# A change to a kernel

A Trainium2 kernel in raw Bass. Each change is traced through the code before it is run; then its result is given, and at the end why.

## The inputs

From the reference program:

~~~python
D_MODEL = 1024
BATCH = 1
SEQ = 128
DEPTH = 2
DEC_BATCH = 1
DEC_SEQ = 512
PAST_LEN = 128
GRID_W = 64
Q_BLOCK = 128
ROPE_THETA = 10000.0
DIFF_HEADS = 4
DIFF_HEAD_DIM = 64
DIFF_V_DIM = 2 * DIFF_HEAD_DIM
DIFF_QK_WIDTH = DIFF_HEADS * 2 * DIFF_HEAD_DIM
DIFF_WIDTH = DIFF_HEADS * DIFF_V_DIM
GQA_HEADS = 8
GQA_KV_HEADS = 2
GQA_HEAD_DIM = 64
GQA_GROUP = GQA_HEADS // GQA_KV_HEADS
GQA_WIDTH = GQA_HEADS * GQA_HEAD_DIM
GQA_KV_WIDTH = GQA_KV_HEADS * GQA_HEAD_DIM
FOURIER_GROUPS = 4
FOURIER_GROUP_DIM = 128
FOURIER_WIDTH = FOURIER_GROUPS * FOURIER_GROUP_DIM
N_BRANCH = 3
BRANCH_WIDTH = 512
IN_SIZES = (DIFF_QK_WIDTH, DIFF_QK_WIDTH, DIFF_WIDTH, GQA_WIDTH, GQA_KV_WIDTH, GQA_KV_WIDTH,
            FOURIER_WIDTH, N_BRANCH * D_MODEL)
IN_COLS = sum(IN_SIZES)
PEER_HEADS = 8
PEER_KEYS = 128
PEER_EXPERTS = PEER_KEYS * PEER_KEYS
PEER_QUERY_DIM = 128
PEER_HALF = PEER_QUERY_DIM // 2
PEER_TOPK = 16
PEER_CHUNK = 128
DEEPNORM_ALPHA = (2 * DEPTH) ** 0.25
def setup_inputs(seed: int = 0) -> dict:
    key = jax.random.key(seed)
    ks = jax.random.split(key, 24)
    def nrm(k, shape, scale):
        return jax.random.normal(k, shape, jnp.float32) * scale
    d = D_MODEL
    return {
        'x_prompt': nrm(ks[0], (BATCH, SEQ, d), 1.0),
        'x_sample': nrm(ks[1], (DEC_BATCH, DEC_SEQ, d), 1.0),
        'cache_diff_k': nrm(ks[2], (DEC_BATCH, DEPTH, PAST_LEN, DIFF_HEADS, 2 * DIFF_HEAD_DIM), 1.0),
        'cache_diff_v': nrm(ks[3], (DEC_BATCH, DEPTH, PAST_LEN, DIFF_HEADS, DIFF_V_DIM), 1.0),
        'cache_gqa_k': nrm(ks[4], (DEC_BATCH, DEPTH, PAST_LEN, GQA_KV_HEADS, GQA_HEAD_DIM), 1.0),
        'cache_gqa_v': nrm(ks[5], (DEC_BATCH, DEPTH, PAST_LEN, GQA_KV_HEADS, GQA_HEAD_DIM), 1.0),
        'c': nrm(ks[6], (DEC_BATCH, d), 1.0),
        'c_ctx': nrm(ks[7], (d,), 1.0),
        'w_mod': nrm(ks[8], (DEPTH, d, 6 * d), 0.5 * d ** -0.5),
        'b_mod': nrm(ks[9], (DEPTH, 6 * d), 0.01),
        'w_in': nrm(ks[10], (DEPTH, d, IN_COLS), d ** -0.5),
        'diff_lam': nrm(ks[11], (DEPTH, 4, DIFF_HEAD_DIM), 0.1),
        'diff_norm_g': 1.0 + nrm(ks[12], (DEPTH, DIFF_V_DIM), 0.01),
        'q_norm_g': 1.0 + nrm(ks[13], (DEPTH, GQA_HEAD_DIM), 0.01),
        'k_norm_g': 1.0 + nrm(ks[14], (DEPTH, GQA_HEAD_DIM), 0.01),
        'w_branch': nrm(ks[15], (DEPTH, N_BRANCH, BRANCH_WIDTH, d), DEEPNORM_BETA * BRANCH_WIDTH ** -0.5),
        'w_out': nrm(ks[16], (DEPTH, d, d), DEEPNORM_BETA * d ** -0.5),
        'ln_g': 1.0 + nrm(ks[17], (DEPTH, 2, d), 0.01),
        'ln_b': nrm(ks[18], (DEPTH, 2, d), 0.01),
        'peer_wq': nrm(ks[19], (DEPTH, d, PEER_HEADS * PEER_QUERY_DIM), d ** -0.5),
        'peer_subkeys': nrm(ks[20], (DEPTH, PEER_HEADS, 2, PEER_KEYS, PEER_HALF), PEER_HALF ** -0.5),
        'peer_u': nrm(ks[21], (DEPTH, PEER_EXPERTS, d), d ** -0.5),
        'peer_v': nrm(ks[22], (DEPTH, PEER_EXPERTS, d), DEEPNORM_BETA),
    }
def setup_inputs(seed=0):
    import zlib
    import numpy as np
    out = dict(_drawn_inputs(seed))
    spreads = {}
    factors = {'cache_diff_k': 7.599,
     'cache_diff_v': 7.265,
     'cache_gqa_k': 8.0,
     'cache_gqa_v': 8.0,
     'b_mod': 3.993,
     'diff_lam': 8.0,
     'diff_norm_g': 8.0,
     'q_norm_g': 8.0,
     'k_norm_g': 5.68}
    for name, (base, spread) in spreads.items():
        noise = np.random.default_rng([zlib.crc32(name.encode()), seed]).standard_normal(out[name].shape)
        drawn = base * np.exp(spread * noise) if base else spread * noise
        out[name] = __import__('jax').numpy.asarray(drawn.astype(out[name].dtype))
    for name, factor in factors.items():
        out[name] = (out[name] * factor).astype(out[name].dtype)
    return out
~~~

## The kernel

This version passes the check below. Parts that the changes do not touch are left out, as marked.

~~~python
from contextlib import ExitStack
import concourse.bass as bass
from concourse import mybir
from concourse.alu_op_type import AluOpType as ALU
F32 = mybir.dt.float32
F32R = mybir.dt.float32r
U32 = mybir.dt.uint32
ACT = mybir.ActivationFunctionType
AX = mybir.AxisListType
P = 128
D = 1024
KC = D // P
LAYERS = 2
NT = 5
T = NT * P
TH = T // 2
# ... lines 17 to 19 left out
ALPHA = float((2 * LAYERS) ** 0.25)
# ... lines 21 to 23 left out
RING = 4
SLOT = 2048
MOD1, GQ, KV, DQ, DK, DV, FZ, DFT, MOD2 = 0, 8, 10, 11, 13, 15, 17, 19, 21
MERGE, OUT, SUB, WQA, WQB, PEER = 37, 55, 59, 60, 64, 68
NB = KEYS // 2
PER_LAYER = PEER + 2 * NB
POSITION = [n % RING for n in range(WQA)] + [(n - WQA) % 3 for n in range(WQA, PEER)] \
    + [n % RING for n in range(PEER, PER_LAYER)]
FILLS = [POSITION.count(p) for p in range(RING)]
N_STD = 6
# ... lines 34 to 40 stand in the diff
UNITS = 8
N_UNIT = NT * UNITS
TURN_GROUPS = 12
N_T = NT * TURN_GROUPS
# ... lines 45 to 52 left out
N_SPLIT = 2 * NB
N_V = 10 * NB
PARAM_DMAS = 4
C_ID, C_IOTA, C_COS, C_SIN, C_NSIN, C_ROPEC, C_ROPES, C_ONE, C_LAM = 0, 128, 256, 384, 512, 640, 768, 896, 1024
# ... lines 57 to 63 stand in the diff
        def sem(name):
            return ctx.enter_context(nc.semaphore(name))
        slab_floats = 53200
        slab_at = -(-nc.sbuf_base // 32) * 32
        ctx.enter_context(nc.sbuf_tensor("slab", [P, slab_floats], F32))
        def at(name, shape, offset, dt=F32):
            size = 1
            for s in shape:
                size *= s
            assert offset + size <= slab_floats, (name, offset, size)
            t = nc.alloc_sbuf_tensor_at(name, [P] + list(shape), dt, offset=slab_at + 4 * offset)
            return t, offset + -(-size // 8) * 8
# ... lines 76 to 80 left out
        cnd, o = at("cnd", [KC, 2], o)
        cnds, o = at("cnds", [KC, 2], o)
        stats, o = at("stats", [NT, 2, 6], o)
        mv, o = at("mv", [NT, 2], o)
        var, o = at("var", [64], o)
        std, o = at("std", [64], o)
        rstd, o = at("rstd", [64], o)
# ... lines 88 to 90 left out
        rsum, o = at("rsum", [2, 2], o)
        rinv, o = at("rinv", [4, 2], o)
        rneg, o = at("rneg", [2], o)
        ring_at = o
# ... lines 95 to 105 stand in the diff
        q_at = o
        qT, o = at("qT", [8, T], o)
        k_at = o
        kT, o = at("kT", [5, 768], o)
        V, o = at("V", [6, 640], o)
        f_at = o
        fT, o = at("fT", [4, T], o)
        ck_at = o
        ckb, _ = at("ckb", [640], ck_at)
        qcur, o = at("qcur", [8, P], ck_at)
        tmp_at = o
        lamp, _ = at("lamp", [2, 64], tmp_at + 4096)
# ... lines 118 to 123 stand in the diff
        pT, t = at("pT", [2, 2, 5, P], t)
        o = t
        mhi, t = at("mhi", [2, SLOT], ck_at, F32R)
        assert t <= tmp_at + 3840
        sg, t = at("sg", [2, T], tmp_at + 3840 + 2 * D)
        mtmp, t = at("mtmp", [T], t)
        otmp, t = at("otmp", [2, 256], t)
        oall, _ = at("oall", [NT, D], z_at)
# ... lines 132 to 138 stand in the diff
        mT_hi, _ = at("mT_hi", [KC, T], q_at, F32R)
        gate1, _ = at("gate1", [2, D], tmp_at + 3840)
        mrow, _ = at("mrow", [1024], slab_floats - 1024)
        o = arena
        stg, o = at("stg", [2, NB, 2, 64], o)
        xn2, _ = at("xn2", [2, D], arena)
        qT2, o = at("qT2", [8, T], o)
        ohA, _ = at("ohA", [4, 4, P], o)
        work, o = at("work", [16, P], o)
        ohE, _ = at("ohE", [2, 4, P], o)
        ohB, _ = at("ohB", [2, 4, P], o + 1024)
        cand, o = at("cand", [8, 256], o)
        score, o = at("score", [16, P], o)
        qcur2, _ = at("qcur2", [8, P], ring_at + POSITION[SUB] * SLOT + 1024)
# ... lines 153 to 173 left out
        lnr2, _ = at("lnr2", [2, D], hi_at)
# ... lines 175 to 178 left out
        PS = ctx.enter_context(nc.psum_tensor("PS", [P, 8 * 512], F32))
        def bank(b, a=0, e=512):
            return PS[:, b * 512 + a:b * 512 + e]
        def two_banks(b, n):
            return PS[:, b * 512:(b + 2) * 512].rearrange("p (b n) -> p b n", b=2)[:, :, 0:n]
        slot_full = [sem(f"slot_full{i}") for i in range(RING)]
# ... lines 185 to 198 left out
        row_ready = sem("row_ready")
        var_ready = sem("var_ready")
        std_ready = sem("std_ready")
        xn_ready = sem("xn_ready")
        xT_full = sem("xT_full")
        hT_ready = sem("hT_ready")
        z_full = sem("z_full")
# ... lines 206 to 222 left out
        pT_ready = sem("pT_ready")
        o_full = sem("o_full")
        o_ready = sem("o_ready")
# ... lines 226 to 233 stand in the diff
        mT_lo_ready = sem("mT_lo_ready")
        mg_full = sem("mg_full")
        sg_ready = sem("sg_ready")
        mg_done = sem("mg_done")
        out_full = sem("out_full")
        out_done = sem("out_done")
# ... lines 240 to 265 left out
        layer_done = sem("layer_done")
        y_stored = sem("y_stored")
        block = ctx.enter_context(nc.Block())
        def wait_slot(eng, l, n, extra=0):
            p = POSITION[n]
            eng.wait_ge(slot_full[p], 16 * (l * FILLS[p] + POSITION[:n].count(p) + 1 + extra))
# ... lines 272 to 292 left out
        def _(sp):
            def load(l, n):
                sp.dma_start(ring[:, POSITION[n], :],
                             weights[bass.ds(l * PER_LAYER + n, 1)].rearrange("o p f -> (o p) f")
                             ).then_inc(slot_full[POSITION[n]], 16)
            with sp.Fori(0, LAYERS) as l:
# ... lines 299 to 309 left out
                with sp.Fori(0, NB // 2 - 2) as i:
                    for u in range(4):
# ... lines 312 to 316 left out
                        sp.dma_start(ring[:, (RING + 1 + u) % RING, :],
                                     weights[bass.ds(l * PER_LAYER + i * 4 + (PEER + RING + 1 + u), 1)]
                                     .rearrange("o p f -> (o p) f")
                                     ).then_inc(slot_full[(RING + 1 + u) % RING], 16)
                for s in range(2 * NB - 3, 2 * NB):
                    old = s - RING
# ... lines 323 to 327 left out
            sp.wait_ge(layer_done, LAYERS)
# ... lines 329 to 331 left out
        def _(pool):
            pool.dma_start(const[:, :], consts).then_inc(setup, 16)
            pool.dma_start(x[:, :, :], x_in.rearrange("t p d -> p t d")).then_inc(setup, 16)
            pool.dma_start(cnd[:, :, :], cond.rearrange("p (k s) -> p k s", s=2)).then_inc(setup, 16)
            with pool.Fori(0, LAYERS) as l:
                def one(ap):
                    return ap[bass.ds(l, 1)]
                pool.wait_ge(layer_free, l + 1)
                pool.dma_start(bc[:, :], one(bcol).rearrange("o p n -> (o p) n")).then_inc(params, 16)
# ... lines 341 to 346 stand in the diff
                pool.dma_start(one(new_dk).rearrange("o p n -> (o p) n"), z[:, 0, 0, :]).then_inc(kv_stored, 16)
                pool.dma_start(one(new_dv).rearrange("o p n -> (o p) n"), V[:, 0, 0:512]).then_inc(kv_stored, 16)
                pool.dma_start(one(new_gv).rearrange("o p n -> (o p) n"), V[:, 0, 512:640]).then_inc(kv_stored, 16)
# ... lines 350 to 355 stand in the diff
                        g = idxT[:, 2, bass.ds(i * 16 + 4 * u, 4)].unsqueeze(2).broadcast_to([P, 4, P])
                        nc.gpsimd.tensor_tensor(ohB[:, u % 2, :, :], ohE[:, u % 2, :, :], g, ALU.mult).then_inc(oh_ready, 1)
                    for u in range(4):
# ... lines 359 to 367 left out
                def load_g(b, u):
                    pool.dma_start(G[:, u, :, :, :].rearrange("p g j t -> p (g j t)"),
                                   gate_matrix[bass.ds(b, 1)].rearrange("o p n -> (o p) n")
# ... lines 371 to 378 left out
                pool.dma_start(lnr2[:, :, :], lnrows[bass.ds(l * 2 + 1, 1)].rearrange("o a n -> (o a n)")
                               .partition_broadcast(P)).then_inc(ln2_rows, 16)
            pool.wait_ge(kv_stored, 64 * LAYERS)
        @block.tensor
        def _(pe):
            mm = nc.tensor.matmul
            def group(out, pairs):
                for n, (a, b) in enumerate(pairs):
                    last = mm(out, a, b, start=(n == 0), stop=(n == len(pairs) - 1))
                return last
            def turn(out, in_):
                return nc.tensor.transpose(out, in_, ident)
            with pe.Fori(0, LAYERS) as l:
                def three(out, a_hi, a_lo, b_hi, b_lo, first, final):
                    mm(out, a_hi, b_hi, start=first, stop=False)
                    mm(out, a_hi, b_lo, start=False, stop=False)
                    return mm(out, a_lo, b_hi, start=False, stop=final)
                def modulation(slot, out, extra=0):
                    wait_slot(pe, l, slot, extra)
                    w = ring[:, slot % RING, :].rearrange("p (k n) -> p k n", k=KC)
                    group(out, [(cnds[:, c, :], w[:, c, :]) for c in range(KC)]).then_inc(mod_full, 1)
# ... lines 400 to 408 left out
                for n in range(2):
                    mod_columns(layer_at(l, N_COL, n + 1), bank(0, 16 * n, 16 * n + 16))
                def ln_turn(part, src):
                    for t in range(NT):
                        pe.wait_ge(xn_ready, layer_at(l, 10, 5 * part + t + 1))
                        for h in range(2):
                            j = 10 * part + 2 * t + h
                            if 2 * t + h >= 4:
                                pe.wait_ge(hT_ready, layer_at(l, N_HT, j - 3))
                            for c in range(4):
                                last = turn(bank(4 + j % 4, c * P, c * P + P), src[:, t % 2, (4 * h + c) * P:(4 * h + c + 1) * P])
                            last.then_inc(xT_full, 1)
# ... lines 421 to 434 stand in the diff
                    if j >= 2:
                        pe.wait_ge(tr_ready, layer_at(l, N_TR, j - 1))
                    for c, a in enumerate(ins):
                        last = turn(bank(4 + j % 2, c * P, c * P + P), a)
# ... lines 439 to 462 left out
                pe.wait_ge(z_ready, layer_at(l, N_Z, N_Z))
# ... lines 464 to 498 left out
                def attend(t, nk):
# ... lines 500 to 521 left out
                    def turn_probs(u, m):
# ... lines 523 to 526 left out
                        src = wd[:, u % 2, :] if u < 4 else prob[:, u % 2, m, :]
# ... lines 528 to 544 left out
                    if nk == 5:
                        for k in range(4):
                            modulation(MOD2 + k, PS[0:2, 1536 + 256 * k:1792 + 256 * k], t - 1)
                        mod_columns(l * N_COL + t + 2, bank(6, 0, 16))
# ... lines 549 to 559 left out
                for w in range(2):
                    pe.wait_ge(diag_ready, layer_at(l, 2, w + 1))
                    for s in range(2):
                        for h in range(2):
                            last = mm(bank(4 * w + 2 * s + h), const[:, C_ONE:C_ONE + P], diag[:, w, s, 4 * h:4 * h + 4, :],
                                      start=True, stop=True)
                    last.then_inc(row_full, 1)
                pe.wait_ge(row_ready, layer_at(l, 2, 2))
                pe.wait_ge(dn_ready, l + 1)
                for t in range(NT):
                    for h in range(2):
                        j = 2 * t + h
                        if j >= 4:
                            pe.wait_ge(br_ready, layer_at(l, N_BR, j - 3))
                        for c in range(4):
# ... lines 575 to 581 stand in the diff
                        wb = ring[:, (slot + 1) % RING, :].rearrange("p (c n) -> p c n", c=4)
                        for dc in range(4):
                            j = 8 * n + 4 * half + dc
                            g = j // 2
                            if dc % 2 == 0:
                                pe.wait_ge(mlo_ready, layer_at(l, N_MSPLIT, g + 1))
                            wg_hi = mhi[:, g % 2, :].rearrange("p (c n) -> p c n", c=KC)
                            wg_lo = ring_lo[:, split_slot(g) % RING, :].rearrange("p (c n) -> p c n", c=KC)
# ... lines 590 to 593 left out
                            for th in range(2):
                                ts = slice(th * TH, th * TH + TH)
                                for c in range(KC):
                                    three(bank(b + 2 + th, 0, TH), wg_hi[:, c, g0:g0 + P], wg_lo[:, c, g0:g0 + P],
                                          h_hi[:, c, ts], hT_lo[:, c, ts], c == 0, c == KC - 1)
                            if dc == 0:
                                wait_slot(pe, l, slot + 1)
                            for th in range(2):
                                ts = slice(th * TH, th * TH + TH)
                                src = [fT[:, c, ts] if n == 2 else brT[:, 4 * n + c, ts] for c in range(4)]
                                last = group(bank(b + th, 0, TH),
                                             [(wb[:, c, dc * P:dc * P + P], src[c]) for c in range(4)])
                            last.then_inc(mg_full, 1)
                pe.wait_ge(mT_lo_ready, layer_at(l, KC, KC))
                for k in range(4):
                    pe.wait_ge(mlo_ready, layer_at(l, N_MSPLIT, 12 + k + 1))
                    w_hi = mhi[:, k % 2, :].rearrange("p (c n) -> p c n", c=KC)
                    w_lo = ring_lo[:, (OUT + k) % RING, :].rearrange("p (c n) -> p c n", c=KC)
                    for t in range(NT):
                        j = 5 * k + t
                        if j >= 4:
                            pe.wait_ge(out_done, layer_at(l, N_OUT, j - 3))
# ... lines 616 to 668 left out
                def up(b, s, wait_gelu=True):
                    uh = ring_hi[:, s, :].rearrange("p (c j n) -> p c j n", c=KC, j=2)
                    ul = ring_lo[:, s, :].rearrange("p (c j n) -> p c j n", c=KC, j=2)
                    for j in range(2):
                        if wait_gelu:
                            pe.wait_ge(gelu_ready, l * (2 * NB) + b * 2 + (j - 1))
                        for c in range(KC):
                            for th in range(2):
                                ts = slice(th * TH, th * TH + TH)
# ... lines 678 to 696 left out
                up(0, PEER % RING, wait_gelu=False)
# ... lines 698 to 721 left out
        def _(act):
# ... lines 723 to 726 left out
            nc.scalar.copy(used, const[:, 0:1]).then_inc(tile_expanded, 1)
            with act.Fori(0, LAYERS) as l:
# ... lines 729 to 731 left out
                def modulate(part):
                    for t in range(NT):
                        s = 0 if t == 0 else 1
                        for h in range(2):
                            j = 10 * part + 2 * t + h
                            act.wait_ge(xT_full, layer_at(l, N_HT, j + 1))
                            for c in range(4):
                                k = 4 * h + c
                                q = 24 * part + k
# ... lines 741 to 746 stand in the diff
                        act.wait_ge(col_full, n)
                    nc.scalar.copy(mrow[0:2, :], src).then_inc(mrow_ready, 1)
                for n in range(2):
                    mod_rows(layer_at(l, N_MOD, 4 * n + 4), layer_at(l, N_COL, n) if n else None, PS[0:2, 1024 * n:1024 * n + 1024])
# ... lines 751 to 757 stand in the diff
                        j = 5 * k + t
                        act.wait_ge(z_full, layer_at(l, N_Z, j + 1))
                        src = bank(j % 4, 0, 256)
                        if k < 2:
                            dst = z[:, 0, t, :].rearrange("p (c v d) -> p c v d", c=4, v=2)[:, :, k, :]
                            last = nc.scalar.copy(dst, src.rearrange("p (c d) -> p c d", c=4))
                        elif k == 2:
                            nc.scalar.copy(zk[:, t, :], src[:, 0:P])
                            last = nc.scalar.copy(V[:, t, 512:640], src[:, P:256])
                        else:
                            n = (k - 3) // 2
                            cols = slice(256 * ((k - 3) % 2), 256 * ((k - 3) % 2) + 256)
# ... lines 770 to 775 stand in the diff
                    act.wait_ge(tr_full, layer_at(l, N_TR, j + 1))
                    src = bank(4 + j % 2, 0, n * P)
                    if dst.ndim == 3:
                        src = src.rearrange("p (c n) -> p c n", c=n)
                    nc.scalar.copy(dst, src).then_inc(tr_ready, 1)
# ... lines 781 to 804 left out
                def dft_out2(k):
                    act.wait_ge(f2_full, layer_at(l, N_F, k + 1))
                    src = bank(6 + k % 2)
                    if k == 0:
                        nc.scalar.copy(fT[:, :, 0:P], src.rearrange("p (g n) -> p g n", g=4)).then_inc(f2_ready, 1)
                    else:
                        nc.scalar.copy(fT[:, k - 1, P:T], src).then_inc(f2_ready, 1)
# ... lines 812 to 816 left out
                def attend(t, nk):
# ... lines 818 to 820 left out
                    cols = slice(0, P) if nk == 1 else bass.ds(t * P, P)
                    nc.scalar.copy(qcur[:, :, :], qT[:, :, cols]).then_inc(qcur_ready, 1)
# ... lines 823 to 831 left out
                    def probs_out(u, m):
# ... lines 833 to 836 left out
                        if nk == 1:
                            nc.scalar.copy(pT[:, u % 2, m, 0, :], four[:, 0:P]).then_inc(pT_ready, 1)
                        else:
                            nc.scalar.copy(pT[:, u % 2, m, 0:4, :].rearrange("p k n -> p (k n)"), four)
                            nc.scalar.copy(pT[:, u % 2, m, 4, :], fifth).then_inc(pT_ready, 1)
# ... lines 842 to 850 left out
                attend(0, 1)
                with act.Fori(1, NT) as t:
                    attend(t, 5)
                for w, dst in enumerate((gate1, gate2)):
                    act.wait_ge(row_full, layer_at(l, 2, w + 1))
# ... lines 856 to 862 stand in the diff
                        act.wait_ge(br_full, layer_at(l, N_BR, j + 1))
                        nc.scalar.copy(brT[:, 4 * h:4 * h + 4, t * P:t * P + P],
                                       bank(j % 4).rearrange("p (c n) -> p c n", c=4)).then_inc(br_ready, 1)
                def slot_hi(g):
                    wait_slot(act, l, split_slot(g))
                    nc.scalar.copy(mhi[:, g % 2, :], ring[:, split_slot(g) % RING, :]).then_inc(mhi_ready, 1)
                def merged_hi(c):
                    act.wait_ge(mg_done, layer_at(l, N_MG, 16 + c + 1))
                    nc.scalar.copy(mT_hi[:, c, :], mT[:, c, :]).then_inc(mT_hi_ready, 1)
# ... lines 872 to 891 left out
                for j in range(4):
                    act.wait_ge(q_full, layer_at(l, N_Q, j + 1))
                    nc.scalar.copy(qT2[:, 2 * j:2 * j + 2, 0:P],
                                   bank(4 + j, 0, 256).rearrange("p (h n) -> p h n", h=2)).then_inc(q_ready, 1)
                act.drain()
                def query_tile(t):
                    cols = slice(t * P, t * P + P) if isinstance(t, int) else bass.ds(t * P, P)
                    nc.scalar.copy(qcur2[:, :, :], qT2[:, :, cols]).then_inc(qcur2_ready, 1)
                def copy_scores(t):
                    act.wait_ge(sc_full, l * NT + t + 1)
                    nc.scalar.copy(score[:, :, :].rearrange("p s n -> p (s n)"), PS[:, 0:2048]).then_inc(score_ready, 1)
                def expand_tile(t, first=False, final=False):
# ... lines 904 to 908 left out
                    nc.scalar.copy(idxT[:, :, :].rearrange("p a n -> p (a n)"), bank(4, 0, 3 * P)).then_inc(idxT_ready, 1)
                    if not final:
                        copy_scores(t + 1)
                    for half in range(2):
# ... lines 913 to 915 left out
                        with act.Fori(0, 4) as i:
                            for u in range(4):
                                act.wait_ge(quad_full, l * N_QUAD + t * QUADS + i * 4 + (16 * half + u + 1))
                                nc.scalar.copy(st[:, :, bass.ds(i * 16 + 4 * u, 4)],
                                               bank(4 + u).rearrange("p (t j) -> p j t", t=4)).then_inc(quad_ready, 1)
# ... lines 921 to 925 left out
                    nc.scalar.copy(used, const[:, 0:1]).then_inc(tile_expanded, 1)
# ... lines 927 to 929 left out
                for j in range(4, N_Q):
                    act.wait_ge(q_full, layer_at(l, N_Q, j + 1))
                    nc.scalar.copy(qT2[:, j - 4, P:T], bank(4 + j % 4)).then_inc(q_ready, 1)
# ... lines 933 to 939 left out
                nc.scalar.copy(hT_hi[:, :, :], hT[:, :, :]).then_inc(hhi_ready, 1)
                def split_hi(s, n):
                    act.wait_ge(slot_full[s], 16 * (l * FILLS[s] + n + (POSITION[:PEER].count(s) + 1)))
                    nc.scalar.copy(ring_hi[:, s, :], ring[:, s, :]).then_inc(hi_ready, 1)
# ... lines 944 to 954 left out
                with act.Fori(0, NB // 2 - 1) as i:
                    for u in range(2):
                        gelu(i * 2 + (u + 1), 0)
                        s = (3 + 2 * u) % RING
                        split_hi(s, i + (3 + 2 * u) // RING)
                        gelu(i * 2 + (u + 1), 1)
                        s = (4 + 2 * u) % RING
                        split_hi(s, i + (4 + 2 * u) // RING)
# ... lines 963 to 967 left out
        def _(dve):
            tt, ts_, copy = nc.vector.tensor_tensor, nc.vector.tensor_scalar, nc.vector.tensor_copy
            stt = nc.vector.scalar_tensor_tensor
            reduce = nc.vector.tensor_reduce
            dve.wait_ge(setup, 48)
            nc.vector.memset(lamw[:, 10:11], 0.0).then_inc(ring_free, 1)
            copy(lamw[:, 8:10], const[:, 0:2]).then_inc(layer_free, 1)
# ... lines 975 to 991 stand in the diff
                    for t in range(NT):
                        if t >= 2:
# ... lines 994 to 1006 stand in the diff
                    tt(x[:, :, :], x[:, :, :], g, ALU.mult)
                    dve.drain()
                    last = tt(x[:, :, :], x[:, :, :], b, ALU.add)
                    return last
                dve.wait_ge(params, layer_at(l, 16 * PARAM_DMAS, 16 * PARAM_DMAS))
                lv = row[:, 0:256].rearrange("p (a b d) -> p a b d", a=2, b=2)
                tt(lamp[:, :, :], lv[:, :, 0, :], lv[:, :, 1, :], ALU.mult)
                dve.drain()
                reduce(lamw[:, 0:2], lamp[:, :, :], AX.X, ALU.add).then_inc(lam_sum, 1)
                dve.wait_ge(lam_exp, l + 1)
                tt(lamw[:, 4:5], lamw[:, 2:3], lamw[:, 3:4], ALU.subtract)
                copy(lamw[:, 6:7], const[:, bass.ds(l * 2 + (C_LAM + 1), 1)])
                dve.drain()
                tt(lamw[:, 4:5], lamw[:, 4:5], const[:, bass.ds(l * 2 + C_LAM, 1)], ALU.add)
                dve.drain()
                ts_(lamw[:, 5:6], lamw[:, 4:5], -1.0, None, ALU.mult)
                dve.wait_ge(col_full, layer_at(l, N_COL, 2))
                cols = PS[:, 0:64].rearrange("p (q s) -> p q s", s=2)
                tt(modc[:, 0:8, :], cols[:, 0:8, :], bc[:, 0:8].unsqueeze(2).broadcast_to([P, 8, 2]), ALU.add)
# ... lines 1026 to 1031 stand in the diff
                    c = ropec.unsqueeze(2).broadcast_to([P, 4, heads, 32])
                    s = ropes.unsqueeze(2).broadcast_to([P, 4, heads, 32])
                    r = [rot[:, n, 0:4 * heads * 32].rearrange("p (t h f) -> p t h f", t=4, h=heads) for n in range(4)]
                    tt(r[0], xe, c, ALU.mult)
                    tt(r[1], xo, s, ALU.mult)
                    tt(r[2], xe, s, ALU.mult)
                    tt(r[3], xo, c, ALU.mult)
                    dve.drain()
                    tt(xe, r[0], r[1], ALU.subtract)
                    return tt(xo, r[2], r[3], ALU.add)
                gq = z[:, 0, :, :].rearrange("p t (h d) -> p (t h) d", d=64)
                gk = zk[:, :, :].rearrange("p t (h d) -> p (t h) d", d=64)
                dve.wait_ge(z_ready, layer_at(l, N_Z, 15))
                for v, n0, n in ((gq, 0, 40), (gk, 40, 10)):
                    tmp = sq[:, 0:64 * n].rearrange("p (n d) -> p n d", d=64)
                    tt(tmp, v, v, ALU.mult)
                    dve.drain()
                    reduce(var[:, n0:n0 + n], tmp, AX.X, ALU.add)
                    dve.drain()
                ts_(var[:, 0:50], var[:, 0:50], 1.0 / 64, EPS, ALU.mult, ALU.add).then_inc(var_ready, 1)
                root_wait(1)
                nc.vector.reciprocal(rstd[:, 0:50], std[:, 0:50])
                dve.drain()
                for v, n0, n, g0 in ((gq, 0, 40, 256), (gk, 40, 10, 320)):
                    tt(v, v, rstd[:, n0:n0 + n].unsqueeze(2).broadcast_to([P, n, 64]), ALU.mult)
                    dve.drain()
                    tt(v, v, row[:, g0:g0 + 64].unsqueeze(1).broadcast_to([P, n, 64]), ALU.mult)
# ... lines 1059 to 1062 left out
                for buf, done in ((1, 25), (0, 35)):
                    dve.drain()
                    dve.wait_ge(z_ready, layer_at(l, N_Z, done))
# ... lines 1066 to 1068 left out
                def attend(t, nk):
# ... lines 1070 to 1073 left out
                    def maxima(u):
# ... lines 1075 to 1079 left out
                        ts_(nbias[:, u % 2, :], smx[:, u % 2, :], -SCALE, None, ALU.mult).then_inc(mx_ready, 1)
                    def weights_of(u):
# ... lines 1082 to 1094 left out
                        stt(wd[:, b, 0:w], prob[:, b, 0, 0:w], rinv[:, u % 4, 0:1], prob[:, b, 1, 0:w],
                            ALU.mult, ALU.add).then_inc(w_ready, 1)
# ... lines 1097 to 1122 left out
                for w, q in ((0, 16), (1, 40)):
                    for s in range(2):
                        last = tt(diag[:, w, s, :, :], ident.unsqueeze(1).broadcast_to([P, KC, P]),
                                  modc[:, q:q + 8, s:s + 1].broadcast_to([P, KC, P]), ALU.mult)
                    last.then_inc(diag_ready, 1)
                ts_(modc[:, 32:40, :], modc[:, 32:40, :], 1.0, None, ALU.add).then_inc(mod_ready, 1)
                dv4 = oall[:, :, 0:512].rearrange("p t (h d) -> p t h d", d=P)
                s4 = sq[:, :].rearrange("p (t h d) -> p t h d", t=NT, h=4)
                tt(s4, dv4, dv4, ALU.mult)
                dve.drain()
                reduce(var[:, 0:20], sq[:, :].rearrange("p (n d) -> p n d", d=P), AX.X, ALU.add)
                dve.drain()
                ts_(var[:, 0:20], var[:, 0:20], 1.0 / P, EPS, ALU.mult, ALU.add).then_inc(var_ready, 1)
                root_wait(2)
                nc.vector.reciprocal(rstd[:, 0:20], std[:, 0:20])
                dve.drain()
                ts_(rstd[:, 0:20], rstd[:, 0:20], lamw[:, 6:7], None, ALU.mult)
                dve.drain()
                tt(dv4, dv4, rstd[:, 0:20].rearrange("p (t h) -> p t h", t=NT).unsqueeze(3).broadcast_to([P, NT, 4, P]),
                   ALU.mult)
# ... lines 1143 to 1150 stand in the diff
                    tt(ring_lo[:, p, :], ring[:, p, :], mhi[:, g % 2, :].bitcast(F32), ALU.subtract).then_inc(mlo_ready, 1)
                def merged_lo(c):
                    dve.wait_ge(mT_hi_ready, layer_at(l, KC, c + 1))
                    tt(mT_lo[:, c, :], mT[:, c, :], mT_hi[:, c, :].bitcast(F32), ALU.subtract).then_inc(mT_lo_ready, 1)
                slot_lo(0)
                slot_lo(1)
                for j in range(N_MG):
# ... lines 1158 to 1163 left out
                    if n == 0:
                        tt(m, two_banks(b, TH), s, ALU.mult).then_inc(mg_done, 1)
                    else:
                        tt(tm, two_banks(b, TH), s, ALU.mult)
                        dve.drain()
                        tt(m, m, tm, ALU.add).then_inc(mg_done, 1)
                        dve.drain()
                    if j % 2:
                        slot_lo(j // 2 + 2)
                    if j >= 18:
# ... lines 1174 to 1179 stand in the diff
                    cols = slice(256 * k, 256 * k + 256)
# ... lines 1181 to 1192 stand in the diff
                with dve.Fori(0, NT) as t:
                    dve.wait_ge(score_ready, l * NT + t + 1)
                    nc.vector.memset(pm[:, :], 0.0)
                    for s in range(16):
# ... lines 1197 to 1210 left out
                    tt(c4, sv[:, 0:8, :].unsqueeze(3).broadcast_to([P, 8, TOPK, TOPK]),
                       sv[:, 8:16, :].unsqueeze(2).broadcast_to([P, 8, TOPK, TOPK]), ALU.add)
                    dve.drain()
                    copy(sif[:, :, :], si[:, :, :])
# ... lines 1215 to 1229 left out
                    tt(pv[:, :, :], pv[:, :, :], pm[:, 8:16].unsqueeze(2).broadcast_to([P, 8, TOPK]),
                       ALU.subtract).then_inc(best_ready, 1)
# ... lines 1232 to 1252 left out
                    tt(idx[:, 2, :].rearrange("p (h k) -> p h k", h=8), pw[:, :, :],
                       pm[:, 8:16].unsqueeze(2).broadcast_to([P, 8, TOPK]), ALU.mult).then_inc(idx_ready, 1)
# ... lines 1255 to 1273 left out
                tt(hT_lo[:, :, :], hT[:, :, :], hT_hi[:, :, :].bitcast(F32), ALU.subtract).then_inc(hlo_ready, 1)
                def split_lo(s, n):
                    dve.wait_ge(hi_ready, l * N_SPLIT + n + 1)
                    tt(ring_lo[:, s, :], ring[:, s, :], ring_hi[:, s, :].bitcast(F32), ALU.subtract).then_inc(split_ready, 1)
                def weigh(b, j, u, gcount):
# ... lines 1279 to 1286 left out
                    tt(W_lo[:, u, j, :], wtmp[:, :], W_hi[:, u, j, :].bitcast(F32), ALU.subtract).then_inc(W_ready, 1)
                    dve.drain()
                def add_up(b, n0, n1, par):
                    for n in range(n0, n1):
# ... lines 1291 to 1293 left out
                        tt(a, a, bank(4 + (10 * par + n) % 4), ALU.add).then_inc(v_done, 1)
# ... lines 1295 to 1298 left out
                with dve.Fori(0, NB // 2 - 1) as i:
                    for u in range(2):
# ... lines 1301 to 1303 left out
                        split_lo((3 + 2 * u) % RING, i * 4 + (3 + 2 * u))
                        weigh(i * 2 + (u + 1), 1, v, gc)
                        add_up(i * 2 + u, 0, 5, u)
                        split_lo((4 + 2 * u) % RING, i * 4 + (4 + 2 * u))
# ... lines 1308 to 1315 left out
                for t in range(NT):
                    tt(acc[:, t, :], acc[:, t, :], gate2[:, 0 if t == 0 else 1, :], ALU.mult)
                dve.drain()
                stt(x[:, :, :].rearrange("p t d -> p (t d)"), x[:, :, :].rearrange("p t d -> p (t d)"), ALPHA,
# ... lines 1320 to 1326 stand in the diff
    f = np.float64
    n = np.arange(P)
    ang = 2 * np.pi * ((n[:, None] * n[None, :]) % P) / P
# ... lines 1330 to 1336 left out
    for layer in range(LAYERS):
# ... lines 1338 to 1344 left out
    dft = [(g(ang) / np.sqrt(f(4 * P))).astype(np.float32).reshape(4, P, 4 * P).transpose(1, 0, 2).reshape(P, SLOT)
           for g in (np.cos, np.sin)]
    return table, dft
def weight_stream(np, w_mod, w_in, w_branch, w_out, peer_wq, peer_subkeys, peer_u, peer_v, dft):
    out = np.zeros((LAYERS, PER_LAYER, P, SLOT), np.float32)
    def columns(w, c0, width=256):
        return w[:, c0:c0 + width].reshape(-1, P, width).transpose(1, 0, 2).reshape(P, -1)
    for l in range(LAYERS):
# ... lines 1353 to 1356 left out
        for k, c0 in enumerate(starts):
            s[GQ + k] = columns(w_in[l], c0)
        s[DFT], s[DFT + 1] = dft
        for n in range(3):
            for half in range(2):
                slot = MERGE + 6 * n + 3 * half
                s[slot + 1] = columns(w_branch[l, n], 512 * half, 512)
                for g in range(2):
                    s[slot + 2 * g] = columns(w_in[l], 2816 + n * D + 512 * half + 256 * g)
# ... lines 1366 to 1369 left out
        u = peer_u[l].reshape(P, NB, 2, KC, P).transpose(1, 4, 3, 2, 0).reshape(NB, P, SLOT)
        v = peer_v[l].reshape(P, NB, 2, D).transpose(1, 0, 2, 3).reshape(NB, P, SLOT)
# ... lines 1372 to 1375 left out
    return out.reshape(LAYERS * PER_LAYER, P, SLOT)
def build(nc):
    def dram(name, shape, kind):
        return nc.dram_tensor(name, shape, F32, kind=kind).ap()
    ins = {n: dram(n, s, "ExternalInput") for n, s in (
        ("weights", (LAYERS * PER_LAYER, P, SLOT)), ("consts", (P, NCONST)), ("x_in", (NT, P, D)),
        ("cond", (P, 2 * KC)), ("bcol", (LAYERS, P, 48)), ("rows", (LAYERS, 512)),
        ("lnrows", (LAYERS * 2, 2, D)), ("cache_k", (LAYERS, P, 640)), ("cache_v", (LAYERS, P, 640)))}
    outs = {n: dram(n, s, "ExternalOutput") for n, s in (
# ... lines 1385 to 1391 stand in the diff
    rows = np.concatenate([i["diff_lam"].reshape(LAYERS, 256), i["q_norm_g"], i["k_norm_g"], i["diff_norm_g"]], 1)
    b = i["b_mod"]
    return {
        "weights": weight_stream(np, i["w_mod"], i["w_in"], i["w_branch"], i["w_out"], i["peer_wq"],
                                 i["peer_subkeys"], i["peer_u"], i["peer_v"], dft),
        "consts": table,
        "x_in": np.concatenate([i["x_prompt"].reshape(1, P, D), i["x_sample"].reshape(4, P, D)], 0),
        "cond": c(np.stack([i["c_ctx"], i["c"][0]], -1).reshape(KC, P, 2).transpose(1, 0, 2).reshape(P, 2 * KC)),
        "bcol": c(b.reshape(LAYERS, 48, P).transpose(0, 2, 1)),
        "rows": rows,
        "lnrows": c(np.stack([i["ln_g"], i["ln_b"]], 2).reshape(LAYERS * 2, 2, D)),
        "cache_k": np.concatenate([i["cache_diff_k"][0].reshape(LAYERS, P, 512),
                                   i["cache_gqa_k"][0].reshape(LAYERS, P, P)], -1),
        "cache_v": np.concatenate([i["cache_diff_v"][0].reshape(LAYERS, P, 512),
                                   i["cache_gqa_v"][0].reshape(LAYERS, P, P)], -1),
    }
def kernel(**inputs):
# ... lines 1409 to 1416 left out
    return (y[0:1], y[1:].reshape(1, 512, D),
            r["new_dk"].reshape(1, LAYERS, P, 4, P), r["new_dv"].reshape(1, LAYERS, P, 4, P),
            r["new_gk"].reshape(1, LAYERS, P, 2, 64), r["new_gv"].reshape(1, LAYERS, P, 2, 64))
~~~

## The check

Each version is built for the chip and then run in the instruction-level simulator with its race detector on. The run must end, and the outputs must be finite and agree with the reference within bounds. A version can fail by a data race, a semaphore race, a deadlock, NaN or inf, wrong values, a read of memory that it has not written, or a refusal by the build. The simulator fills memory that was never written with NaN and refuses most reads of bytes that still belong to an earlier tile.

## Change 1, to the kernel above

~~~diff
--- before.py
+++ after.py
@@ -34,7 +34,8 @@
 N_MOD = 24
 N_COL = 6
 N_HT = 20
-N_Z = 55
+N_IN = 11
+N_Z = 5 * N_IN
 N_BLK = 4
 N_TR = 18
 N_F = 5
@@ -57,7 +58,7 @@
 NCONST = 1028
 def layer_at(l, per_layer, n):
     return l * per_layer + n
-def trunk(nc, weights, consts, x_in, cond, bcol, rows, lnrows, cache_k, cache_v,
+def trunk(nc, weights, consts, x_in, cond, bcol, rows, lnrows, cache_k, cache_v, x_wait,
           y, new_dk, new_dv, new_gk, new_gv, gate_matrix):
     ctx = ExitStack()
     with ctx:
@@ -95,11 +96,13 @@
         ring, o = at("ring", [RING, SLOT], o)
         ht_at = o
         hT, o = at("hT", [KC, T], o)
+        x_at = o
         x, o = at("x", [NT, D], o)
         gate2, o = at("gate2", [2, D], o)
         arena = o
         ring_lo, _ = at("ring_lo", [RING, SLOT], ring_at, F32R)
         hT_lo, _ = at("hT_lo", [KC, T], ht_at, F32R)
+        h_hi, _ = at("h_hi", [KC, T], x_at, F32R)
         z_at = o
         z, o = at("z", [2, NT, 512], o)
         zk, o = at("zk", [NT, P], o)
@@ -118,6 +121,8 @@
         xn, _ = at("xn", [2, D], tmp_at)
         sq, _ = at("sq", [2560], tmp_at)
         rot, _ = at("rot", [4, 1024], tmp_at)
+        in_hi = [at("in_hi0", [SLOT], f_at, F32R)[0],
+                 at("in_hi1", [SLOT], tmp_at + 4224, F32R)[0]]
         acs, _ = at("acs", [2, 2, 512], tmp_at)
         prob, t = at("prob", [2, 2, 640], tmp_at)
         wd, t = at("wd", [2, 640], t)
@@ -132,7 +137,7 @@
         mT, _ = at("mT", [KC, T], z_at)
         brT, _ = at("brT", [8, T], q_at)
         diag, t = at("diag", [2, 2, KC, P], k_at)
-        h_hi, t = at("h_hi", [KC, T], k_at, F32R)
+        x_mix, t = at("x_mix", [NT, D], k_at)
         lnr, t = at("lnr", [2, D], t)
         assert t <= f_at
         mT_lo, _ = at("mT_lo", [KC, T], z_at, F32R)
@@ -226,8 +231,12 @@
         dn_ready = sem("dn_ready")
         br_full = sem("br_full")
         br_ready = sem("br_ready")
-        hm_hi = sem("hm_hi")
-        hm_lo = sem("hm_lo")
+        x_away = sem("x_away")
+        x_back = sem("x_back")
+        h_hi_ready = sem("h_hi_ready")
+        h_lo_ready = sem("h_lo_ready")
+        in_hi_ready = sem("in_hi_ready")
+        in_lo_ready = sem("in_lo_ready")
         mhi_ready = sem("mhi_ready")
         mlo_ready = sem("mlo_ready")
         mT_hi_ready = sem("mT_hi_ready")
@@ -341,6 +350,12 @@
                 pool.dma_start(row[:, :], one(rows).rearrange("o n -> (o n)").partition_broadcast(P)).then_inc(params, 16)
                 pool.dma_start(ckb[:, :], one(cache_k).rearrange("o p n -> (o p) n")).then_inc(params, 16)
                 pool.dma_start(V[:, 5, :], one(cache_v).rearrange("o p n -> (o p) n")).then_inc(params, 16)
+                pool.dma_start(one(x_wait).rearrange("o t p d -> p (o t) d"), x[:, :, :]).then_inc(x_away, 16)
+                for k in range(N_IN):
+                    p = POSITION[GQ + k]
+                    pool.wait_ge(in_hi_ready, layer_at(l, N_IN, k + 1))
+                    nc.gpsimd.tensor_tensor(ring_lo[:, p, :], ring[:, p, :], in_hi[k % 2][:, :].bitcast(F32),
+                                            ALU.subtract).then_inc(in_lo_ready, 1)
                 pool.wait_ge(blk_ready, layer_at(l, N_BLK, 2))
                 pool.dma_start(one(new_gk).rearrange("o p n -> (o p) n"), zk[:, 0, :]).then_inc(kv_stored, 16)
                 pool.wait_ge(z_ready, layer_at(l, N_Z, 5 * 9))
@@ -350,6 +365,8 @@
                 pool.wait_ge(o_ready, layer_at(l, N_UNIT, N_UNIT))
                 pool.dma_start(lnr[:, :, :], lnrows[bass.ds(l * 2, 1)].rearrange("o a n -> (o a n)")
                                .partition_broadcast(P)).then_inc(ln1_rows, 16)
+                pool.wait_ge(row_ready, layer_at(l, 2, 2))
+                pool.dma_start(x_mix[:, :, :], one(x_wait).rearrange("o t p d -> p (o t) d")).then_inc(x_back, 16)
                 with pool.Fori(0, NT) as t:
                     def gate_quad(i, u):
                         pool.wait_ge(eq_ready, l * N_QUAD + t * QUADS + i * 4 + (u + 1))
@@ -421,14 +438,19 @@
                 ln_turn(0, xn)
                 pe.wait_ge(hT_ready, layer_at(l, N_HT, 10))
                 def project(k):
-                    wait_slot(pe, l, GQ + k)
-                    w = ring[:, (GQ + k) % RING, :].rearrange("p (k n) -> p k n", k=KC)
+                    pe.wait_ge(in_lo_ready, layer_at(l, N_IN, k + 1))
+                    w_hi = in_hi[k % 2][:, :].rearrange("p (k n) -> p k n", k=KC)
+                    w_lo = ring_lo[:, POSITION[GQ + k], :].rearrange("p (k n) -> p k n", k=KC)
                     for t in range(NT):
                         j = 5 * k + t
+                        if k == 0:
+                            pe.wait_ge(h_lo_ready, layer_at(l, NT, t + 1))
                         if j >= 4:
                             pe.wait_ge(z_ready, layer_at(l, N_Z, j - 3))
-                        group(bank(j % 4, 0, 256), [(hT[:, c, t * P:t * P + P], w[:, c, :])
-                                                    for c in range(KC)]).then_inc(z_full, 1)
+                        for c in range(KC):
+                            last = three(bank(j % 4, 0, 256), h_hi[:, c, t * P:t * P + P], hT_lo[:, c, t * P:t * P + P],
+                                         w_hi[:, c, :], w_lo[:, c, :], c == 0, c == KC - 1)
+                        last.then_inc(z_full, 1)
                 tr = [0]
                 def qk_turn(ins):
                     j = tr[0]
@@ -575,7 +597,6 @@
                             last = turn(bank(j % 4, c * P, c * P + P), oall[:, t, (4 * h + c) * P:(4 * h + c + 1) * P])
                         last.then_inc(br_full, 1)
                 pe.wait_ge(br_ready, layer_at(l, N_BR, N_BR))
-                pe.wait_ge(hm_lo, l + 1)
                 for n in range(3):
                     for half in range(2):
                         slot = MERGE + 6 * n + 3 * half
@@ -741,6 +762,9 @@
                                 last = A(hT[:, k, t * P:t * P + P], bank(4 + j % 4, c * P, c * P + P), ACT.Identity,
                                          bias=modc[:, q, s:s + 1], scale=modc[:, q + 8, s:s + 1])
                             last.then_inc(hT_ready, 1)
+                        if part == 0:
+                            act.drain()
+                            nc.scalar.copy(h_hi[:, :, t * P:t * P + P], hT[:, :, t * P:t * P + P]).then_inc(h_hi_ready, 1)
                 def mod_rows(slots, n, src):
                     act.wait_ge(mod_full, slots)
                     if n is not None:
@@ -751,7 +775,15 @@
                 act.wait_ge(lam_sum, l + 1)
                 A(lamw[:, 2:4], lamw[:, 0:2], ACT.Exp).then_inc(lam_exp, 1)
                 root(0, NT)
+                def in_slot_hi(k):
+                    if k < N_IN:
+                        wait_slot(act, l, GQ + k)
+                        nc.scalar.copy(in_hi[k % 2][:, :], ring[:, POSITION[GQ + k], :]).then_inc(in_hi_ready, 1)
+                in_slot_hi(0)
+                in_slot_hi(1)
                 act.wait_ge(mod_ready, layer_at(l, 2, 1))
+                act.wait_ge(x_away, 16 * (l + 1))
+                act.wait_ge(xn_ready, layer_at(l, 10, NT))
                 modulate(0)
                 def project(k):
                     for t in range(NT):
@@ -770,6 +802,7 @@
                             dst = [z[:, 1, t, cols], z[:, 0, t, cols], V[:, t, cols], z[:, 1, t, cols]][n]
                             last = nc.scalar.copy(dst, src)
                         last.then_inc(z_ready, 1)
+                    in_slot_hi(k + 2)
                 tr = [0]
                 def qk_out(dst, n):
                     j = tr[0]
@@ -856,7 +889,6 @@
                     nc.scalar.copy(dst[:, :, :].rearrange("p s n -> p (s n)"),
                                    PS[:, 2048 * w:2048 * w + 2048]).then_inc(row_ready, 1)
                 root(2, 20)
-                nc.scalar.copy(h_hi[:, :, :], hT[:, :, :]).then_inc(hm_hi, 1)
                 for t in range(NT):
                     for h in range(2):
                         j = 2 * t + h
@@ -975,17 +1007,21 @@
             with dve.Fori(0, LAYERS) as l:
                 def root_wait(k):
                     dve.wait_ge(std_ready, layer_at(l, N_STD, k + 1))
-                def statistics():
+                def statistics(src):
                     for t in range(NT):
                         for h in range(2):
-                            nc.vector.bn_stats(stats[:, t, h, :], x[:, t, 512 * h:512 * h + 512])
+                            nc.vector.bn_stats(stats[:, t, h, :], src[:, t, 512 * h:512 * h + 512])
                     dve.drain()
                     for t in range(NT):
                         nc.vector.bn_aggr(mv[:, t, :], stats[:, t, :, :].rearrange("p a b -> p (a b)"))
                     dve.drain()
                     ts_(var[:, 0:NT], mv[:, :, 1], EPS, None, ALU.add).then_inc(var_ready, 1)
-                def ln_out(part, k, dst, src_ready=None):
-                    statistics()
+                def h_low(t):
+                    ts = slice(t * P, t * P + P)
+                    dve.wait_ge(h_hi_ready, layer_at(l, NT, t + 1))
+                    tt(hT_lo[:, :, ts], hT[:, :, ts], h_hi[:, :, ts].bitcast(F32), ALU.subtract).then_inc(h_lo_ready, 1)
+                def ln_out(part, k, dst):
+                    statistics(x)
                     root_wait(k)
                     nc.vector.reciprocal(rstd[:, 0:NT], std[:, 0:NT])
                     dve.drain()
@@ -994,13 +1030,13 @@
                             dve.wait_ge(xT_full, layer_at(l, N_HT, 10 * part + 2 * (t - 1)))
                         ts_(dst[:, t % 2, :], x[:, t, :], mv[:, t, 0:1], rstd[:, t:t + 1],
                             ALU.subtract, ALU.mult).then_inc(xn_ready, 1)
-                def post_norm(k, rows_sb):
-                    statistics()
+                def post_norm(k, src, rows_sb):
+                    statistics(src)
                     root_wait(k)
                     nc.vector.reciprocal(rstd[:, 0:NT], std[:, 0:NT])
                     dve.drain()
                     for t in range(NT):
-                        ts_(x[:, t, :], x[:, t, :], mv[:, t, 0:1], rstd[:, t:t + 1], ALU.subtract, ALU.mult)
+                        ts_(x[:, t, :], src[:, t, :], mv[:, t, 0:1], rstd[:, t:t + 1], ALU.subtract, ALU.mult)
                     dve.drain()
                     g = rows_sb[:, 0, :].unsqueeze(1).broadcast_to([P, NT, D])
                     b = rows_sb[:, 1, :].unsqueeze(1).broadcast_to([P, NT, D])
@@ -1026,6 +1062,8 @@
                 stt(modc[:, 8:16, :], cols[:, 8:16, :], 1.0, bc[:, 8:16].unsqueeze(2).broadcast_to([P, 8, 2]),
                     ALU.add, ALU.add).then_inc(mod_ready, 1)
                 ln_out(0, 0, xn)
+                for t in range(NT):
+                    h_low(t)
                 def rotary(v, heads):
                     e = v.rearrange("p t h (f two) -> p t h f two", two=2)
                     xe, xo = e[:, :, :, :, 0], e[:, :, :, :, 1]
@@ -1143,8 +1181,6 @@
                 dve.drain()
                 tt(dv4, dv4, row[:, 384:512].unsqueeze(1).unsqueeze(1).broadcast_to([P, NT, 4, P]),
                    ALU.mult).then_inc(dn_ready, 1)
-                dve.wait_ge(hm_hi, l + 1)
-                tt(hT_lo[:, :, :], hT[:, :, :], h_hi[:, :, :].bitcast(F32), ALU.subtract).then_inc(hm_lo, 1)
                 def slot_lo(g):
                     p = split_slot(g) % RING
                     dve.wait_ge(mhi_ready, layer_at(l, N_MSPLIT, g + 1))
@@ -1174,6 +1210,7 @@
                         merged_lo(j - 18)
                 merged_lo(6)
                 merged_lo(7)
+                dve.wait_ge(x_back, 16 * (l + 1))
                 for j in range(N_OUT):
                     k, t = j // 5, j % 5
                     s = 0 if t == 0 else 1
@@ -1181,12 +1218,12 @@
                     dve.wait_ge(out_full, layer_at(l, N_OUT, j + 1))
                     tt(otmp[:, j % 2, :], bank(j % 4, 0, 256), gate1[:, s, cols], ALU.mult)
                     dve.drain()
-                    stt(x[:, t, cols], x[:, t, cols], ALPHA, otmp[:, j % 2, :], ALU.mult, ALU.add).then_inc(out_done, 1)
+                    stt(x_mix[:, t, cols], x_mix[:, t, cols], ALPHA, otmp[:, j % 2, :], ALU.mult, ALU.add).then_inc(out_done, 1)
                     if j in (4, 9):
                         slot_lo(13 + (j + 1) // 5)
                 dve.drain()
                 dve.wait_ge(ln1_rows, 16 * (l + 1))
-                post_norm(3, lnr)
+                post_norm(3, x_mix, lnr)
                 dve.drain()
                 ln_out(1, 4, xn2)
                 scores = score
@@ -1320,7 +1357,7 @@
                     acc[:, :, :].rearrange("p t d -> p (t d)"), ALU.mult, ALU.add)
                 dve.drain()
                 dve.wait_ge(ln2_rows, 16 * (l + 1))
-                post_norm(5, lnr2).then_inc(layer_done, 1)
+                post_norm(5, x, lnr2).then_inc(layer_done, 1)
                 dve.drain()
                 copy(lamw[:, 8:10], const[:, 0:2]).then_inc(layer_free, 1)
 def constants(np):
@@ -1385,7 +1422,8 @@
         ("y", (NT, P, D)), ("new_dk", (LAYERS, P, 512)), ("new_dv", (LAYERS, P, 512)),
         ("new_gk", (LAYERS, P, P)), ("new_gv", (LAYERS, P, P)))}
     gate_matrix = dram("gate_matrix", (NB, P, 2 * T), "Internal")
-    trunk(nc, **ins, **outs, gate_matrix=gate_matrix)
+    x_wait = dram("x_wait", (LAYERS, NT, P, D), "Internal")
+    trunk(nc, **ins, **outs, gate_matrix=gate_matrix, x_wait=x_wait)
 def layouts(np, i):
     c = np.ascontiguousarray
     table, dft = constants(np)
~~~

### Trace

**Step 1. Hunks in order.**
- Constants: `N_IN = 11`, `N_Z = 5 * N_IN`, which is still 55.
- `trunk` gains `x_wait`, a DRAM tensor.
- `h_hi` moves from `k_at` to `x_at`, over `x`.
- `in_hi0` at `f_at` and `in_hi1` at `tmp_at + 4224`, 2048 floats each, F32R.
- `x_mix` takes the old place of `h_hi` at `k_at`.
- Semaphores `hm_hi` and `hm_lo` go; `x_away`, `x_back`, `h_hi_ready`, `h_lo_ready`, `in_hi_ready`, `in_lo_ready` come.
- Pool: stores `x` to `x_wait`, makes eleven subtractions into `ring_lo`, later loads `x_mix`.
- PE: `project` becomes a three-term product; the `hm_lo` wait goes.
- ACT: `h_hi` is made per token tile in `modulate(0)`; `in_slot_hi`; two new waits before `modulate(0)`; the old `h_hi` copy goes.
- DVE: `statistics(src)`, `h_low`, `post_norm(k, src, ...)`, the mixing on `x_mix`, a wait on `x_back`.
- Builder: `x_wait` as an Internal tensor of shape (2, 5, 128, 1024).

**Step 2. Sizes and placement.** `x` is [5, 1024] = 5120 floats and `h_hi` is [8, 640] = 5120, so the overlay is exact. `fT` is 4 × 640 = 2560 floats, so `in_hi0` with 2048 fits inside it. `lamp` is at `tmp_at + 4096` with 128 floats and ends at 4224, where `in_hi1` begins; `rot` ends at 4096. `in_hi1` ends at `tmp_at + 6272`. `otmp` ends at `tmp_at + 8320`: `sg` starts at 5888 and takes 1280, `mtmp` 640, `otmp` 512. That must be within the slab, so `mrow`, in the slab's last 1024 floats, starts at `tmp_at + 7296` or later. There is no overlap of `in_hi1` with `mrow`. From `k_at`, `x_mix` takes 5120 and `lnr` 2048, in total 7168, against 3840 + 3840 = 7680 up to `f_at`; the assert holds.

**Step 3. Operands.** Does the Pool subtraction touch PSUM? It reads `ring` and `in_hi` and writes `ring_lo`, all in SBUF. The rule in the Trainium skill, on PSUM, that GpSimd cannot access PSUM is not met. `N_IN` counts slots GQ = 8 to FZ + 1 = 18, which is eleven.

**Step 4. Store of `x`.** Is `x` complete when Pool issues `pool.dma_start(one(x_wait)..., x[:, :, :]).then_inc(x_away, 16)`? Pool has passed `pool.wait_ge(layer_free, l + 1)`. In layer 0 the increment comes from DVE after `dve.wait_ge(setup, 48)`, the total of three loads. In layer 1 it follows `post_norm(5, x, lnr2)` and a drain. The source is settled. The ACT wait `x_away >= 16 * (l + 1)` holds the overwriting of `x` until the store has landed; it depends on no later compute, since Pool's DMAs before it use other semaphores and need no value from ACT.

**Step 5. The other readers of `x`.** Before `h_hi` overwrites `x`, DVE must have read all five tiles in `ln_out`. The new line for that is `act.wait_ge(xn_ready, layer_at(l, 10, NT))`, in layer 0 a value of 5. `xn_ready` gets one increment per `ts_(dst[:, t % 2, :], x[:, t, :], ...)`. So ACT stands before `modulate(0)` until DVE has done t = 0 to 4. Memory is protected, but can DVE reach t = 4 with ACT held there?

**Step 6. DVE in `ln_out(0, 0, xn)`, layer 0.** `xn` has two buffers. For t >= 2 the loop has `dve.wait_ge(xT_full, layer_at(l, N_HT, 10 * part + 2 * (t - 1)))`:
- t = 0, 1: no wait; `xn_ready` = 2.
- t = 2: `xT_full >= 2`.
- t = 3: `xT_full >= 4`.
- t = 4: `xT_full >= 6`.

**Step 7. PE in `ln_turn(0, xn)`, layer 0.** For each t it waits `xn_ready >= t + 1`, then for each h has j = 2t + h and one `last.then_inc(xT_full, 1)`. If `2 * t + h >= 4` it first waits `hT_ready >= j - 3`.
- t = 0: j = 0, 1; `xT_full` = 2. DVE does t = 2; `xn_ready` = 3.
- t = 1: j = 2, 3; `xT_full` = 4. DVE does t = 3; `xn_ready` = 4.
- t = 2: `xn_ready >= 3` holds. j = 4 waits `hT_ready >= 1`.

The count per half agrees with `N_HT` = 20: two parts, five tiles, two halves. So the increment is not per tile, and it cannot reach 6 without j = 4 and j = 5.

**Step 8. Who raises `hT_ready`?** The only printed increment is `last.then_inc(hT_ready, 1)` in ACT's `modulate`. The first call in the layer is `modulate(0)`, behind the new wait for `xn_ready >= 5`. Previously the code went into `modulate(0)` after `mod_ready` only, and emptied bank 4 as soon as `xT_full` was 1. The cycle is:
- ACT waits for `xn_ready` 5; it is 4.
- DVE, at t = 4, waits for `xT_full` 6; it is 4.
- PE, at j = 4, waits for `hT_ready` 1; it is 0.

Could a leftover count help? Layer 0 starts from zero and the values are per-layer multiples, so nothing is spare. Could Pool move it? Pool waits on `in_hi_ready`; ACT issued `in_slot_hi(0)` and `in_slot_hi(1)` earlier, so Pool makes two `ring_lo` slots and then waits for a third. It increments none of the three semaphores.

**Step 9. Does anything stop the run earlier?** Before that point come `in_slot_hi(0)` and `in_slot_hi(1)`, writing `in_hi0` and `in_hi1`. They follow `root(0, NT)`, whose place in the order needs DVE's `var_ready` of this layer, after the previous layer's DVE work. In layer 0 nothing else has used these bytes by that point in the printed lines. `lamp`, in use by DVE near that time, is disjoint (step 2).

**Step 10. Remaining places.** `h_low(t)` reads `hT`, which also holds `hT_lo` in place; it waits `h_hi_ready`, raised after the ACT copy has read `hT`. PE waits `h_lo_ready` per tile at k = 0, which covers the removed `hm_lo`. `in_hi[k % 2]` is rewritten by `in_slot_hi(k + 2)` after ACT has seen `z_full` of all five tiles of k, so PE has read it; PE's own start needed `in_lo_ready`, so Pool had read it too. `x_mix` loads after `row_ready` 2, when `diag` has been consumed. Whether the stores of `V`, whose first floats lie under `x_mix`, are waited for earlier is not in the printed lines; that stays open and would come later in the run.

**Step 11. Forecast.** The wait for all five `xn_ready` closes a three-engine cycle in layer 0 on every schedule, because each queue holds its wait in program order. Any possible race on `V` lies after it. The run should stop with ACT, DVE and PE blocked on `xn_ready`, `xT_full` and `hT_ready`.

Verdict before the run: it deadlocks (chance of passing: 2 in 100).

### Result

The version deadlocked.

~~~text
DeadlockException: Deadlock detected!
simulate(): machine quiescent with 15 timeline(s) still parked — deadlock:
  Core 0: PE waits for ACT, ACT waits for DVE, DVE waits for PE.
  The program has branches, so an instruction said to be still to come may never run.
  Core 0: PE is stuck at I-1360 (Matmult, kernel.py:407): hT_ready (Sem123) is 0 and must be >= 1. ACT I-7381 (Activation, kernel.py:762) would add 1, but comes 4 instructions after I-10876, where ACT is stuck; 19 more instructions would add to it.
  Core 0: ACT is stuck at I-10876 (FusedRegOps, just before kernel.py:762): xn_ready (Sem121) is 4 and must be >= 5. DVE I-9118 (TensorScalarPtr, kernel.py:1031) adds 1 on each pass of its loop, and DVE is stuck in that loop at I-9133; 9 more instructions would add to it.
  Core 0: DVE is stuck at I-9133 (TensorScalarP
~~~

## Trying a fix

Step 8 found it: PE stuck at hT_ready 0 of 1, ACT at xn_ready 4 of 5, DVE, cut in the message, at xT_full by that step. Only the copies into h_hi overwrite x, so the wait must guard them, after modulate(0); earlier hT tiles must be released first.

~~~diff
--- before.py
+++ after.py
@@ -763,7 +763,4 @@
                                          bias=modc[:, q, s:s + 1], scale=modc[:, q + 8, s:s + 1])
                             last.then_inc(hT_ready, 1)
-                        if part == 0:
-                            act.drain()
-                            nc.scalar.copy(h_hi[:, :, t * P:t * P + P], hT[:, :, t * P:t * P + P]).then_inc(h_hi_ready, 1)
                 def mod_rows(slots, n, src):
                     act.wait_ge(mod_full, slots)
@@ -784,6 +781,9 @@
                 act.wait_ge(mod_ready, layer_at(l, 2, 1))
                 act.wait_ge(x_away, 16 * (l + 1))
+                modulate(0)
                 act.wait_ge(xn_ready, layer_at(l, 10, NT))
-                modulate(0)
+                act.drain()
+                for t in range(NT):
+                    nc.scalar.copy(h_hi[:, :, t * P:t * P + P], hT[:, :, t * P:t * P + P]).then_inc(h_hi_ready, 1)
                 def project(k):
                     for t in range(NT):
~~~

ACT now raises hT_ready with no wait on DVE's last tile, so PE, then DVE, can finish. All writes of h_hi still follow x_away and the fifth xn_ready, and h_hi_ready still gets five increments per layer. No space changes. The remaining risk is a hidden second fault: x_mix covers the first rows of V, whose stores are likely awaited in left-out DVE lines, because diag already reaches into V. A pass is likely. Chance of passing: 81 in 100.

The patched version passed the check.

The run confirms that the cycle is gone and that no second fault showed; the patched version was not run on a chip. The patch cures the fault, but no copy into `h_hi`, and so no `h_low`, now begins before all five tiles are modulated. The cycle itself asks only that tile 0 be modulated before the wait for `xn_ready`, since `hT_ready` 2 lets PE bring `xT_full` to 6. The wait for `x_away` could move down to the copies too. "Only the copies into h_hi overwrite x" is false: `post_norm` writes `x[:, t, :]` later. That left-out lines await the stores of `V` remains a guess.

## Why change 1 failed

The rule comes from the code: a wait ahead of a consumer must not ask for more than its two `xn` buffers and four banks let the producers deliver. Before the change `h_hi` lay at `k_at`, so ACT needed no such wait.

A chip would hang too: the waits are real semaphore waits, and the Trainium skill, on hangs, lists an unsatisfiable set of them as a cause.

The trace in hindsight. The forecast was right, and steps 6 to 8 decided it. The failing result settles that nothing stopped the run earlier (step 9). Step 10 left open whether the stores of `V` finish before `x_mix` is loaded over its first 1280 floats; that rests on left-out lines, and the failing run never got there. In the patched version Pool still issues that load, with no `kv_stored` wait ahead of it in the printed lines; its check reported no race, which settles nothing about the chip.

To carry over. When a buffer is laid over a producer's source and a wait for the producer's full count is put before the consumer, run the double-buffer and bank waits by hand to see whether that count can be reached before the consumer starts.
